# A change to a kernel

A Trainium2 kernel in Tile. Each change is traced through the code before it is run; then its result is given, and at the end why.

## The inputs

From the reference program:

~~~python
D_MODEL = 1024
BATCH = 1
SEQ = 1024
DEPTH = 2
DEC_BATCH = 8
DEC_SEQ = 1
PAST_LEN = 8192
PAGE_SIZE = 128
HEAD_DIM = 64
MIX_W = D_MODEL
GROUP_W = MIX_W // 4
N_NSA_HEADS = GROUP_W // HEAD_DIM
N_NSA_KV = 1
NSA_G = N_NSA_HEADS // N_NSA_KV
L_CMP = 32
L_SLC = 64
N_SEL = 16
WINDOW = 512
CMP_HID = 4 * HEAD_DIM
Q_BLOCK = 64
N_HG_HEADS = GROUP_W // HEAD_DIM
HG_DK = HEAD_DIM
HG_DV = HEAD_DIM
HG_CHUNK = 64
POOL_SIZES = (2, 4, 8, 16)
POOL_CH = GROUP_W // len(POOL_SIZES)
POOL_BUF = max(POOL_SIZES) - 1
N_MEM = 256
N_MEM_HEADS = 4
MEM_HD = GROUP_W // N_MEM_HEADS
ROPE_THETA = 10000.0
EPS = 1e-6
IN_WIDTHS = (N_NSA_HEADS * HEAD_DIM, 6 * N_NSA_KV * HEAD_DIM, 3 * N_NSA_HEADS,
             GROUP_W, GROUP_W, GROUP_W, GROUP_W, GROUP_W, MIX_W)
IN_W = sum(IN_WIDTHS)
kernel_name = 'hybrid_nsa_hgrn2_pool_memory_decode_step'
~~~

The reference program's inputs, by name, type and shape:

~~~text
x_prompt: float32 [1, 1024, 1024]
x_sample: float32 [8, 1, 1024]
mem_prompt: float32 [1, 256, 1024]
cache_nsa: float32 [2, 640, 128, 4, 1, 64]
cache_nsa_win: float32 [2, 8, 512, 2, 1, 64]
state_hgrn: float32 [2, 8, 4, 64, 64]
state_pool: float32 [2, 8, 15, 256]
cache_mem: float32 [2, 8, 256, 2, 4, 64]
page_table: int32 [8, 64]
norm_g: float32 [2, 1024]
w_in: float32 [2, 1024, 2956]
w_out: float32 [2, 1024, 1024]
nsa_qn: float32 [2, 64]
nsa_kn: float32 [2, 3, 64]
cmp_pe: float32 [2, 2, 32, 64]
cmp_w1: float32 [2, 2, 2048, 256]
cmp_w2: float32 [2, 2, 256, 64]
hg_lb: float32 [2, 256]
hg_on: float32 [2, 256]
pool_w: float32 [2, 4, 64, 64]
pool_scale: float32 [2, 256]
mem_norm: float32 [2, 1024]
w_mem_kv: float32 [2, 1024, 512]
mem_qn: float32 [2, 64]
mem_kn: float32 [2, 64]
~~~

## The kernel

This version passes the check below. Parts that the changes do not touch are left out, as marked.

~~~python
import math
import numpy as np
import concourse.bass as bass
import concourse.tile as tile
from concourse import mybir
from concourse.bass import ds
F32 = mybir.dt.float32
F32R = mybir.dt.float32r
BF = mybir.dt.bfloat16
I32 = mybir.dt.int32
U32 = mybir.dt.uint32
U8 = mybir.dt.uint8
# ... lines 13 to 16 left out
PSUM = bass.MemoryType.PSUM
# ... lines 18 to 33 left out
def _const_array():
    cols = {}
    parts = []
    at = 0
    def put(name, a):
# ... lines 39 to 43 left out
        parts.append(full)
# ... lines 45 to 72 left out
        same = (i[:, None] // (2 * lv)) == (i[None, :] // (2 * lv))
# ... lines 74 to 78 left out
class Lane:
    def __init__(self, pool, pre, alias=None, own=None, **tags):
        self.pool, self.pre, self.alias, self.own, self.tags = pool, pre, alias or {}, own or {}, tags
        self.at, self.use = {}, {}
    def __call__(self, tag):
        tag = self.alias.get(tag, tag)
        if tag == "h" and hasattr(self, "x"):
            return self.x("x")
        if tag in self.own:
            ps = self.own[tag][:self.use.get(tag)]
            self.at[tag] = self.at.get(tag, -1) + 1
            pool, cols, bufs = ps[self.at[tag] % len(ps)], 512, 1
        else:
            pool, (cols, bufs) = self.pool, self.tags[tag]
        return pool.tile([128, cols], F32, name=f"{self.pre}{tag}", tag=f"{self.pre}{tag}", bufs=bufs)
class Net:
# ... lines 95 to 137 left out
    def setup(self, ctx):
        tc, nc, a = self.tc, self.nc, self.a
        self.cp = ctx.enter_context(tc.tile_pool(name="const", bufs=1))
        self.dp = ctx.enter_context(tc.tile_pool(name="dram", bufs=1, space=DRAM))
        self.cst = self.cp.tile([128, NCONST], F32, name="cst")
        self.ident = self.c("ident")
        self.identr = self.cp.tile([128, 128], F32R, name="identr")
        self.mdiag = self.cp.tile([128, 128], F32R, name="mdiagr")
        self.mfar = self.cp.tile([128, 128], F32R, name="mfarr")
        self.lev = {lv: self.cp.tile([128, 128], U8, name=f"levm{lv}") for lv in LEVELS}
        self.half = self.cp.tile([128, 1], F32, name="half")
        nc.vector.memset(self.half, 0.5)
        self.ones = self.cp.tile([128, 128], F32, name="ones")
        nc.vector.memset(self.ones, 1.0)
        self.pts = self.cp.tile([1, NB * PAGES], I32, name="pts")
        self.idxc = self.cp.tile([128, L, NB * PAGES // 4], I32, name="idxc")
# ... lines 154 to 166 left out
        self.zero = self.cp.tile([128, 1], F32, name="zero")
# ... lines 168 to 197 left out
    def lane_pe(self, i0):
        return [i for i in self.nc.cur_bb.bb.instructions[i0:] if i.engine == ET.PE]
# ... lines 200 to 213 left out
        st = xp.tile([128, 4], F32, name="xst")
# ... lines 215 to 306 left out
        nc = self.nc
        w_in = self.a["w_in"][l]
        for n, m in enumerate(mts, 1 if self.steps else 0):
            c0, (kind, j) = self.MT[m]
            w = self.load_w(wp, w_in[:, c0:c0 + 128], 128, **kw)
            for c in range(3):
                ps = self.lane("x" if self.steps and 3 * n + c >= 9 and (3 * n + c) % 2 else "a")[:, :344]
                sl = slice(344 * c, 344 * c + 344)
                for k in range(KT):
                    with self.after(1.04 * (3 * n + c + k / 8 - 18) / 24):
                        self.mm3(ps, w[0][:, k], w[1][:, k], self.hTh[:, k, sl], self.hTl[:, k, sl], k == 0, k == KT - 1)
                fo = xp.tile([128, 344], F32, name="fo")
                if kind == "z":
                    th = xp.tile([128, 344], F32, name="fth")
                    nc.scalar.copy(fo, ps)
                    nc.scalar.activation(th, fo, AF.Tanh, scale=0.5)
                    nc.vector.scalar_tensor_tensor(fo, th, 1.0, fo, op0=OP.add, op1=OP.mult)
                else:
                    nc.scalar.copy(fo, ps)
                nc.sync.dma_start((self.zd if kind == "z" else self.hfd)[j][:, sl], fo)
    def headnorm(self, x, gain, pool, tag):
        nc = self.nc
        p, h = x.shape[0], x.shape[1]
        sq = pool.tile([128, h, 64], F32, name=f"{tag}sq")[:p]
        st = pool.tile([128, 3, h], F32, name=f"{tag}st")[:p]
        nc.vector.tensor_tensor(sq, x, x, op=OP.mult)
        nc.vector.tensor_reduce(st[:, 0], sq, axis=AX.X, op=OP.add)
        nc.vector.tensor_scalar(st[:, 1], st[:, 0], 1.0 / 64, EPS, op0=OP.mult, op1=OP.add)
        self.rsqrt(st[:, 2], st[:, 1], pool, f"{tag}rs")
        nc.vector.tensor_tensor(x, x, st[:, 2].unsqueeze(2).to_broadcast([p, h, 64]), op=OP.mult)
        if gain is not None:
            g = gain.unsqueeze(1).to_broadcast([p, h, 64]) if len(gain.shape) == 2 else gain
            nc.vector.tensor_tensor(x, x, g, op=OP.mult)
    def post_qkv(self, l, qkv, g, xp):
        nc, a = self.nc, self.a
        ts = slice(3 * g, 3 * g + 3)
        stq = xp.tile([128, 3, 7], F32, name="stq")
        st2 = xp.tile([128, 21], F32, name="st2")
        rsq = xp.tile([128, 21], F32, name="rsq")
        sq = xp.tile([128, 3, 4, 64], F32, name="sq", bufs=1)
        q4 = qkv[:, :, 0:256].rearrange("p t (h d) -> p t h d", d=64)
        k6 = qkv[:, :, 256:640].rearrange("p t (h two d) -> p t h two d", two=2, d=64)
        k3 = k6[:, :, :, 0]
        nc.vector.tensor_tensor(sq, q4, q4, op=OP.mult)
        nc.vector.tensor_reduce(stq[:, :, 0:4], sq, axis=AX.X, op=OP.add)
        nc.vector.tensor_tensor(sq[:, :, 0:3], k3, k3, op=OP.mult)
        nc.vector.tensor_reduce(stq[:, :, 4:7], sq[:, :, 0:3], axis=AX.X, op=OP.add)
        nc.vector.tensor_scalar(st2, stq.rearrange("p t h -> p (t h)"), 1.0 / 64, EPS, op0=OP.mult, op1=OP.add)
        self.rsqrt(rsq, st2, xp, "rsq")
        rv = rsq.rearrange("p (t h) -> p t h", h=7)
        for (x, h0, h, gain) in ((q4, 0, 4, self.qn), (k3, 4, 3, self.kn)):
            gb = gain.unsqueeze(1).to_broadcast([128, 3, h, 64])
            nc.vector.tensor_tensor(x, x, rv[:, :, h0:h0 + h].unsqueeze(3).to_broadcast([128, 3, h, 64]), op=OP.mult)
            nc.vector.tensor_tensor(x, x, gb, op=OP.mult)
            t1 = xp.tile([128, 3, 4, 32], F32, name="rp1", bufs=1)[:, :, :h]
            t2 = xp.tile([128, 3, 4, 32], F32, name="rp2", bufs=1)[:, :, :h]
            cs = self.cos[:, ts].unsqueeze(2).to_broadcast([128, 3, h, 32])
            sn = self.sin[:, ts].unsqueeze(2).to_broadcast([128, 3, h, 32])
            x1, x2 = x[:, :, :, 0:32], x[:, :, :, 32:64]
            t3 = xp.tile([128, 3, 4, 32], F32, name="rp3", bufs=1)[:, :, :h]
            nc.vector.tensor_tensor(t1, x1, cs, op=OP.mult)
            nc.vector.tensor_tensor(t2, x2, sn, op=OP.mult)
            nc.vector.tensor_tensor(t3, x2, cs, op=OP.mult)
            nc.vector.tensor_tensor(x2, x1, sn, op=OP.mult)
            nc.vector.tensor_tensor(x1, t1, t2, op=OP.subtract)
            nc.vector.tensor_tensor(x2, x2, t3, op=OP.add)
        for i in range(3 * g, 3 * g + 3):
            if i < NT:
                nc.sync.dma_start(a["o_nsa_p"][l, 0, i * 128:(i + 1) * 128].rearrange("t c o d -> t (c o d)"),
                                  qkv[:, i - 3 * g, 256:512])
                nc.sync.dma_start(self.kvd[i * 128:(i + 1) * 128], qkv[:, i - 3 * g, 256:384])
                if i >= 4:
                    nc.sync.dma_start(a["o_win_p"][l, 0, (i - 4) * 128:(i - 3) * 128].rearrange("t c o d -> t (c o d)"),
                                      qkv[:, i - 3 * g, 512:640])
            else:
                nc.sync.dma_start(a["o_nsa_s"][l, :, 0].rearrange("b c o d -> b (c o d)"), qkv[:NB, i - 3 * g, 256:512])
                nc.sync.dma_start(a["o_win_s"][l, :, WIN - 1].rearrange("b c o d -> b (c o d)"), qkv[:NB, i - 3 * g, 512:640])
            nc.sync.dma_start(self.qkvd[:, i], qkv[:, i - 3 * g, 0:640])
    def sm_unit(self, S, out, nm, sm):
        self.nc.scalar.activation(out, S, AF.Exp, bias=nm, accum_out=sm)
# ... lines 387 to 405 stand in the diff
        nc, a = self.nc, self.a
        pe = wp.tile([16, 2, 2, 64], F32, name="pe")
        peT = wp.tile([128, 2, 16], F32, name="peT")
        for t in range(2):
            for o in range(2):
                nc.sync.dma_start(pe[:, t, o], a["cmp_pe"][l, t].rearrange("(q two) d -> two q d", two=2)[o if t == 0 else 1 - o])
        ps = self.psT()
        for t in range(2):
            self.tr(ps[:, t * 16:t * 16 + 16], pe[:, t].rearrange("q o d -> q (o d)"))
        nc.vector.tensor_copy(peT.rearrange("p t q -> p (t q)"), ps[:, :32])
        return peT
    def cw2(self, l, xp, w2f):
        nc, a = self.nc, self.a
        w2 = xp.tile([128, 2, 2, 2, 64], F32R, name="w2", bufs=1)
        w2h, w2l = w2[:, :, :, 0], w2[:, :, :, 1]
        w2f = w2f.rearrange("p (t k d) -> p t k d", t=2, k=2)
        nc.sync.dma_start(w2f, a["cmp_w2"][l].rearrange("t (k p) d -> p t k d", p=128))
        self.split(w2h, w2l, w2f, 0.5)
        return w2
# ... lines 425 to 434 stand in the diff
                    nc.sync.dma_start(wf[o * 64:o * 64 + 64], src[o if t == 0 else 1 - o][:, 8 * c:8 * c + 8])
                for h in range(2):
                    hs = slice(4 * h, 4 * h + 4)
                    self.split(w1[t][c][0][:, hs], w1[t][c][1][:, hs], wf[:, hs], lo_eng=("dve", "pool")[c])
        w2 = self.cw2(l, cp["s"], cp["s"].tile([128, 256], F32, name="xs", bufs=2))
        return w1, None, w2, None, self.cbias
    def cload(self, l, u, g, xp, rb):
        nc, a = self.nc, self.a
        parts = []
        for h in range(2):
            n = 6 if h == 0 or u is None else 8
            R = xp.tile([128, 2, n, 64], F32, name=f"R{n}", tag=f"R{n}", bufs=rb if u is not None else 2)
            c1 = n // 2
            dst = R.rearrange("p a (t s) d -> p a t s d", s=c1)[:, :, :, 0:2].rearrange("p a t s d -> p a t (s d)")
            if n == 8:
                at = (u * 4 + g) * 2
                rows = a["cache_nsa"].rearrange("l p (t two) c o d -> (l p t) (two c o d)", two=2)
                for j in range(2):
                    nc.gpsimd.indirect_dma_start(R[:, j].rearrange("p c d -> p (c d)"), None, rows,
                                                 bass.IndirectOffsetOnAxis(ap=self.idxc[:, l, at + j:at + j + 1], axis=0))
            else:
                if u is not None:
                    at = u * 32 + g * 8
                    pages = []
                    for e, a0, an in ((ET.SP, 0, 2), (ET.Activation, 2, 2)):
                        _, p = nc.values_load_multi_w_load_instructions(
                            self.pts[0:1, at + a0:at + a0 + an], engines=[e], min_val=0, max_val=NPHYS - 1,
                            skip_runtime_bounds_check_because="page table entries index the cache's pages")
                        pages += p
                for j in range(4):
                    if u is not None:
                        src = a["cache_nsa"][l, ds(pages[j], 1), :, 0:2, 0, :].rearrange("o (p t) c d -> (o p) t (c d)", t=2)
                    else:
                        t0 = (4 * h + j) * 128
                        src = self.kvd[t0:t0 + 128].rearrange("(p t) d -> p t d", t=2)
                    (nc.scalar if j >= 2 else nc.sync).dma_start(dst[(j % 2) * 64:(j % 2) * 64 + 64, j // 2], src)
            Rs = R.rearrange("p a (t s) d -> p a t s d", s=3) if n == 6 else \
                R[:, :, 1:7].rearrange("p a (t s) d -> p a t s d", s=3)
            nc.vector.tensor_copy(Rs[:, :, :, 2], R[:, :, 0:2])
            parts += [(R[:, pr, c1 - 1:c1 + 1], R[:, pr, c1 + 1:c1 + 3]) for pr in range(2)]
# ... lines 475 to 488 stand in the diff
                pv = ps.rearrange("p (b r) -> p r b", r=16)
                hi = X[t][0][:, :, g * 32:g * 32 + 32]
                lo = X[t][1][:, :, g * 32:g * 32 + 32]
                nc.scalar.copy(hi, pv)
                nc.vector.tensor_tensor(lo, pv, hi.bitcast(F32), op=OP.subtract)
        return X
    def cmm(self, X, W, t):
        ps = self.lane("h")
        for q in range(16):
            w = W[0][t][q // 8]
            self.mm3(ps[:, :256], X[0][:, q], X[1][:, q], w[0][:, q % 8], w[1][:, q % 8], q == 0, q == 15)
        return ps
    def csilu(self, hid, n, bB, xp):
# ... lines 502 to 508 stand in the diff
                xs = hid[t][:32]
            else:
                nc.vector.tensor_tensor(xs[:n], hid[t][:n, :256], bB[:n, t], op=OP.add)
            nc.scalar.activation(th[:n], xs[:n], AF.Tanh, scale=0.5)
            nc.vector.scalar_tensor_tensor(xs[:n], th[:n], 1.0, xs[:n], op0=OP.add, op1=OP.mult)
            ps = self.psT()
            pv = ps[:, :256].rearrange("p (k b) -> p k b", k=2)[:, :, :n]
            for k in range(2):
                self.tr(pv[:, k], xs[:n, k * 128:k * 128 + 128])
            nc.scalar.copy(hh[:, t, :, :n], pv)
            nc.vector.tensor_tensor(hl[:, t, :, :n], pv, hh[:, t, :, :n].bitcast(F32), op=OP.subtract)
        return hh, hl
    def cout(self, hh, hl, n, W):
        w2 = W[2]
        w2h, w2l = w2[:, :, :, 0], w2[:, :, :, 1]
        pk = self.lane("h")
        for k in range(2):
            self.mm3(pk[:64, :n], w2h[:, 0, k], w2l[:, 0, k], hh[:, 0, k, :n], hl[:, 0, k, :n], k == 0, k == 1)
        mm = self.nc.tensor.matmul
        for k in range(2):
            mm(pk[:n, 128:256], hh[:, 1, k, :n], w2[:, 1, k].rearrange("p e d -> p (e d)"), start=k == 0, stop=k == 1)
            if k == 0:
                for j in range(2):
                    mm(pk[:n, 128:192], hl[:, 1, j, :n], w2h[:, 1, j], start=False, stop=False)
        return pk
    def ctail(self, l, u, hid, W, xp):
        nc = self.nc
        hh, hl = self.csilu(hid, 128, W[4], xp)
        pk = self.cout(hh, hl, 128, W)
        ko = xp.tile([64, 128], F32, name="ko")
        vo = xp.tile([128, 64], F32, name="vo")
        nc.scalar.copy(ko, pk[:64, :128])
        nc.scalar.copy(vo, pk[:, 192:256])
        nc.vector.tensor_tensor(vo, pk[:, 128:192], vo, op=OP.add)
        nc.sync.dma_start(self.kctd[l, u // 2][:, u % 2 * 128:u % 2 * 128 + 128], ko)
        nc.sync.dma_start(self.vcd[l, u], vo)
    def cprompt(self, l, wp, xp, other):
        nc, a = self.nc, self.a
        peT = self.cpe(l, wp)
        w2 = self.cw2(l, wp, wp.tile([128, 256], F32, name="w2f"))
        R = self.cload(l, None, 0, xp, 1)
        hid = []
        for t in range(2):
            X = xp.tile([128, 16, 33], F32, name="Xp")
            nc.vector.tensor_copy(X[:, :, 32], peT[:, t])
            ps = self.psT()
            for pr in range(4):
                self.tr(ps[:, pr * 128:pr * 128 + 128], R[pr][t].rearrange("p s d -> p (s d)"))
            nc.vector.tensor_tensor(X[:, :, :32], ps.rearrange("p (b r) -> p r b", r=16),
                                    peT[:, t].unsqueeze(2).to_broadcast([128, 16, 32]), op=OP.add)
            w1 = a["cmp_w1"][l, t].rearrange("(q two d) h -> two d q h", two=2, d=64)
            hp = self.lane("h")
            for c in range(4):
                wf = xp.tile([128, 4, 256], F32, name="pwf", bufs=3)
                for o in range(2):
                    nc.sync.dma_start(wf[o * 64:o * 64 + 64], w1[o if t == 0 else 1 - o][:, 4 * c:4 * c + 4])
                for q in range(4):
                    nc.tensor.matmul(hp[:33, :256], X[:, 4 * c + q], wf[:, q], start=c + q == 0, stop=c == 3 and q == 3)
                for _ in range([0, 2, 4, 6].count(4 * t + c)):
                    next(other, None)
            hs = xp.tile([33, 256], F32, name="phs")
            nc.vector.tensor_copy(hs, hp[:33, :256])
            hid.append(hs)
            pb = self.psT()
            nc.tensor.matmul(pb[:, :256], self.ones[32:33], hs[32:33], start=True, stop=True)
            nc.scalar.copy(self.cbias[:, t], pb[:, :256])
        hh, hl = self.csilu(hid, 32, None, xp)
        pk = self.cout(hh, hl, 32, (None, None, w2))
        nc.vector.tensor_copy(self.Kc.rearrange("p e s n -> p (e s n)"), self.zero.to_broadcast([128, 128]))
        for e in range(2):
            hs = slice(e * 64, e * 64 + 64)
            nc.scalar.copy(self.Kc[0:64, e, 0], pk[:64, :32])
            nc.scalar.copy(self.Kc[64:128, e, 0], pk[:64, :32])
            nc.vector.tensor_tensor(self.Kc[hs, e, 1], pk[:64, :32], self.Kc[0:64, e, 0].bitcast(F32), op=OP.subtract)
        vc = wp.tile([32, 64], F32, name="vcp")
        nc.scalar.copy(vc, pk[:32, 192:256])
        nc.vector.tensor_tensor(vc, pk[:32, 128:192], vc, op=OP.add)
        nc.vector.tensor_copy(self.VcP, self.zero.to_broadcast([128, 128]))
        nc.scalar.copy(self.VcP[:32, 0:64], vc)
        nc.vector.tensor_tensor(self.VcP[:32, 64:128], vc, self.VcP[:32, 0:64].bitcast(F32), op=OP.subtract)
# ... lines 589 to 609 left out
    def nsa_prep(self, i, KV, mcmp, wk):
# ... lines 611 to 637 left out
        cp = self.psT()[:, :256].rearrange("p (h s n) -> p h s n", s=2, n=32)
        for h in range(4):
            nc.tensor.matmul(cp[:, h], QS[:, h], self.Kc[:, h % 2].rearrange("p s n -> p (s n)"), start=True, stop=True)
        bc = [128, 4, 32]
        nc.vector.tensor_tensor(Pc, cp[:, :, 0], mcmp[:, i * 32:i * 32 + 32].unsqueeze(1).to_broadcast(bc), op=OP.add)
        nc.vector.tensor_tensor(Pc, cp[:, :, 1], Pc, op=OP.add)
        cm = wk.tile([128, 4], F32, name="cmx")
        nc.vector.tensor_reduce(cm, Pc, axis=AX.X, op=OP.max)
        nc.vector.tensor_tensor(Pc, Pc, cm.unsqueeze(2).to_broadcast(bc), op=OP.subtract)
        nc.scalar.activation(Pc, Pc, AF.Exp)
        nc.vector.tensor_reduce(cm, Pc, axis=AX.X, op=OP.add)
# ... lines 649 to 655 left out
    def nsa_unit(self, i, hp, QS, KV, Pc, wk, oT):
# ... lines 657 to 660 left out
        w0 = max(0, i - 4) * 128
        nw = nk - w0
        Pt = wk.tile([128, 2, 1664], F32, name="P")
        C = 1 if i < 4 else 2
        st = wk.tile([128, 4, 4, 2], F32, name="nst")
        nm, sm, ex, wg = [st[:, r, :, :C] for r in range(4)]
        chunks = []
        for e in range(2):
            h = 2 * hp + e
            for br in range(2):
                n = nw if br else nk
                c1 = n if C == 1 else (384 if br else 512)
                for c, (c0, m) in enumerate(((0, c1), (c1, n - c1))[:C]):
                    S = self.psS()[:, :m]
                    ks = slice(w0 * br + c0, w0 * br + c0 + m)
# ... lines 676 to 683 left out
                    nc.vector.tensor_reduce(one(nm), S, axis=AX.X, op=OP.max, negate=True)
                    p = Pt[:, e, 1024 * br + c0:1024 * br + c0 + m]
                    self.sm_unit(S, p, one(nm), one(sm))
                    chunks.append((p, one(wg)))
# ... lines 688 to 694 left out
        else:
            bc = tot.unsqueeze(2).to_broadcast([128, 4, 2])
            nc.vector.tensor_reduce(tot, nm, axis=AX.X, op=OP.min)
# ... lines 698 to 700 left out
            nc.vector.tensor_reduce(tot, sm, axis=AX.X, op=OP.add)
# ... lines 702 to 710 left out
        jobs = [(None, self.VcP)] + [(1024 + 128 * j, VS[:, w0 // 128 + j, 1]) for j in range(nw // 128)] \
# ... lines 712 to 714 left out
        for g in range(0, len(jobs), 2):
# ... lines 716 to 722 left out
            pl = wk.tile([128, 512], F32R, name="pl", bufs=2)
            n = 256 * len(pair)
            nc.scalar.copy(ph[:, :n], ps[:, :n])
            nc.vector.tensor_tensor(pl[:, :n], ps[:, :n], ph[:, :n].bitcast(F32), op=OP.subtract)
            for j, (_, V) in enumerate(pair):
                cs = slice(j * 256, j * 256 + 256)
                mm(O[:, :256], V, ph[:, cs], start=g + j == 0, stop=False)
                mm(O[:, :256], V, pl[:, cs], start=False, stop=g + j == last)
# ... lines 731 to 737 left out
    def sample_prep(self, l, pp, sp):
        nc, a = self.nc, self.a
        t = lambda name, shape, dt=F32: pp.tile(shape, dt, name=name)
        qT = self.s_qT = t("qT", [64, NB, 4])
        kTn = self.s_kTn = t("kTn", [64, 2, NB])
        self.s_R = t("R", [32, 64])
        nc.gpsimd.memset(self.s_R, 0.0)
        q = sp.tile([NB, 640], F32, name="qs")
        nc.sync.dma_start(q, self.qkvd[:NB, NT])
        ps = self.psT()
        for hp in range(2):
            self.tr(ps[:, hp * 8:hp * 8 + 8], q[:, hp * 128:hp * 128 + 128])
        self.tr(ps[:64, 16:24], q[:, 384:448])
        self.tr(ps[:64, 24:32], q[:, 512:576])
        qv = qT.rearrange("p b h -> p h b")
        pq = ps[:, 0:16].rearrange("p (hp b) -> p hp b", b=8)
        nc.vector.tensor_copy(qv[:, 0::2], pq[0:64])
        nc.vector.tensor_copy(qv[:, 1::2], pq[64:128])
        nc.vector.tensor_copy(kTn, ps[0:64, 16:32].rearrange("p (s b) -> p s b", b=8))
        nc.sync.dma_start(self.gtd, self.gates[:NB, NT].rearrange("p (h b) -> p h b", b=3))
        self.s_grp = {}
        for (b0, n) in ((0, 8),):
            nm = f"{b0}_{n}"
            r = 4 * n
            QM = t(f"QM{nm}", [128, n // 2, r])
            nc.gpsimd.memset(QM, 0.0)
            for e in range(2):
                x = QM[e * 64:e * 64 + 64]
                x = bass.AP(tensor=x.tensor, offset=x.offset + 4 * e, ap=[x.ap[0], [r + 8, n // 2], [1, 4]])
                nc.vector.tensor_copy(x, qT[:, b0 + e:b0 + n:2])
            QS = t(f"sQS{nm}", [128, n // 2, 32 + r], F32R)
            nc.vector.tensor_copy(QS[:, :, 0:r], QM)
            nc.vector.tensor_tensor(QS[:, :, 32:32 + r], QM, QS[:, :, 0:r].bitcast(F32), op=OP.subtract)
            gT = t(f"gT{nm}", [r, 3])
            nc.sync.dma_start(gT, self.gtd[b0:b0 + n].rearrange("b h r -> (b h) r"))
            vn = t(f"vn{nm}", [n, 2, 64])
            nc.sync.dma_start(vn, self.qkvd[b0:b0 + n, NT, 448:640].rearrange("b (a d) -> b a d", d=64)[:, 0::2])
            self.s_grp[(b0, n)] = QM, QS, gT, vn
    def s_softmax(self, S, P, br, sp):
        nc = self.nc
        st = sp.tile([32, 4], F32, name=f"sst{br}")[:S.shape[0]]
        nc.vector.tensor_reduce(st[:, 1:2], S, axis=AX.X, op=OP.max, negate=True)
# ... lines 780 to 783 left out
    def s_pv(self, P, ks, V, sc, sp, new=None):
# ... lines 785 to 788 left out
        at = 0
# ... lines 790 to 792 left out
        if new is not None:
# ... lines 794 to 809 left out
        nc.vector.tensor_reduce(x, t.rearrange("p b d -> p d b"), axis=AX.X, op=OP.add)
        pn = ps[:32, 448:512]
        nc.tensor.matmul(pn, self.c("sel32")[:n], x, start=True, stop=new is None)
        if new is not None:
            nc.tensor.matmul(pn, pnT, new, start=False, stop=True)
        nc.vector.scalar_tensor_tensor(self.s_R, pn, sc, self.s_R, op0=OP.mult, op1=OP.add)
    def s_tokens(self, K, V, ks, br, grp, sp):
# ... lines 817 to 828 left out
        for p in range(nb // 2):
            for S, (c0, m) in zip(Sg, cs):
                ln = sum(m)
                kh, kl = [sp.tile([128, 512], F32R, name=f"kt{x}", tag=f"kt{x}", bufs=2) for x in "hl"]
# ... lines 833 to 849 left out
        st = self.s_softmax(Ss, Ss, br, sp)
        nc.vector.tensor_tensor(st[:, 3:4], st[:, 3:4], gT[:, br:br + 1], op=OP.mult)
        self.s_pv(Ss, ks, V, st[:, 3:4], sp, vn[:, br - 1])
    def sample_window(self, l, sp):
        W = sp.tile([128, NB, 4, 128], F32, name="W")
        for b in range(NB):
            self.nc.sync.dma_start(W[:, b], self.a["cache_nsa_win"][l, b].rearrange("(c p) k o d -> p c (k o d)", p=128))
        self.s_tokens(lambda b, c, n: W.rearrange("p b c d -> p (b c d)")[:, (4 * b + c) * 128 - n:(4 * b + c) * 128 + 64], lambda c: W[:, :, c, 64:], [128] * 4, 2, (0, NB), sp)
    def sample_select(self, l, grp, sp):
# ... lines 859 to 867 left out
        for q, h in enumerate("hl"):
# ... lines 869 to 874 left out
        st = self.s_softmax(S[:r, :256], Pc, "c", sp)
# ... lines 876 to 879 left out
        nc.vector.tensor_reduce(imp, im[:nb, :256].rearrange("p (n two) -> p n two", two=2), axis=AX.X, op=OP.add)
# ... lines 881 to 902 left out
        for c in range(2):
# ... lines 904 to 908 left out
            nc.vector.tensor_reduce(hf[:, 2, cs], oh, axis=AX.X, op=OP.add)
# ... lines 910 to 969 left out
    def mem_attn(self, l, mp, wk):
# ... lines 971 to 975 left out
        for i in range(2):
# ... lines 977 to 983 left out
            for e in range(2):
                src = pk[e * 64:e * 64 + 64]
                own, oth = slice(e * 64, e * 64 + 64), slice(64 - e * 64, 128 - e * 64)
                nc.scalar.copy(MK[own, e::2, sl], src)
                nc.scalar.copy(MK[oth, e::2, sl], src)
                for hs in (own, oth):
                    nc.vector.tensor_tensor(ML[hs, e::2, sl], src, MK[own, e::2, sl].bitcast(F32), op=OP.subtract)
# ... lines 991 to 1015 left out
    def mem_unit(self, h, e, QM, MK, ML, MV, wk, oT):
# ... lines 1017 to 1025 left out
        st = wk.tile([128, 4, 2], F32, name="mst")
        nc.vector.tensor_reduce(st[:, 1], sv, axis=AX.X, op=OP.max, negate=True)
# ... lines 1028 to 1037 left out
        pl = wk.tile([128, 512], F32R, name="mpl", bufs=1)
        nc.scalar.copy(ph, ps)
        nc.vector.tensor_tensor(pl, ps, ph.bitcast(F32), op=OP.subtract)
        O = self.psA()
        for k in range(2):
            for x in (ph, pl):
                mm(O[:, :256], MV[:, k, h], x[:, k * 256:k * 256 + 256], start=k == 0 and x is ph, stop=k == 1 and x is pl)
# ... lines 1045 to 1047 left out
    def mem_sample(self, l, wk):
# ... lines 1049 to 1055 left out
        for b in range(NB):
# ... lines 1057 to 1060 left out
            nc.vector.tensor_reduce(ST[:, :, b], K.rearrange("p c (h d) -> p c h d", d=64), axis=AX.X, op=OP.add)
# ... lines 1062 to 1064 left out
        st = wk.tile([32, 4], F32, name="msst")
        P = wk.tile([32, 256], F32, name="msP")
        nc.vector.tensor_reduce(st[:, 1:2], S[:32, :256], axis=AX.X, op=OP.max, negate=True)
# ... lines 1068 to 1211 left out
    def hgrn_blocks(self, l, hp, b, t0_, q, k, G, G3, EGl, hv, S0, gB, wk):
# ... lines 1213 to 1237 left out
        for j in range(2):
            x = self.hst.pop(0)
            self.hst.append(x)
# ... lines 1241 to 1247 left out
            S.append(x)
# ... lines 1249 to 1304 left out
        st = wk.tile([128, 3, 4], F32, name="host")
        nc.gpsimd.tensor_tensor(sq, x, x, op=OP.mult)
        nc.vector.tensor_reduce(st[:, 0], sq, axis=AX.X, op=OP.add)
# ... lines 1308 to 1319 left out
    def pool_group(self, l, mp, mw):
# ... lines 1321 to 1330 left out
        for j in range(2):
            W = mw.tile([128, 128], F32, name="pw", tag="moT")
            nc.gpsimd.memset(W, 0.0)
            for e in range(2):
                nc.sync.dma_start(W[e * 64:e * 64 + 64, e * 64:e * 64 + 64], a["pool_w"][l, 2 * j + e])
# ... lines 1336 to 1376 left out
            for e in range(2):
                n = (2, 4, 8, 16)[2 * j + e] - 1
                hs = slice(e * 64, e * 64 + 64)
                nc.vector.tensor_reduce(ss[hs], sv[hs, :, 15 - n:15], axis=AX.X, op=OP.add)
            nc.vector.tensor_tensor(ss, ss, us, op=OP.add)
            nc.vector.scalar_tensor_tensor(ds_, ss, iw, us, op0=OP.mult, op1=OP.subtract)
            for c0, x in ((0, dl[:, 0:512]), (512, dl[:, 512:]), (T, ds_)):
                n = x.shape[1]
                pa = self.psA()
                mm(pa[:, :n], W, x, start=True, stop=True)
# ... lines 1387 to 1390 left out
    def ostart(self, l, wps, xp, yp, fp):
# ... lines 1392 to 1395 left out
        for k in range(KT):
            w = fp.tile([128, D], F32, name="wof", bufs=3)
            h, lo = [wps[k // 4].tile([128, D], F32R, name=f"wo{p}{k}") for p in "hl"]
            nc.sync.dma_start(w, wsrc[:, k])
            if k < 2:
                self.oy.append(self.oprep(l, k, xp, yp))
            self.split(h, lo, w, 0.5)
            self.wo[0].append(h)
            self.wo[1].append(lo)
    def oprep(self, l, i, xp, yp):
# ... lines 1406 to 1414 left out
        y = [yp.tile([128, KT, 128], F32R, name=f"oy{p}", bufs=2) for p in "hl"]
# ... lines 1416 to 1453 left out
    def stageO(self, l, xp, yp):
        nc, a = self.nc, self.a
        for i in range(NT):
# ... lines 1457 to 1463 left out
            if i + 2 < NT:
                at = self.tc.cur_priority
                self.prio(-0.5 + i / 100)
                self.oy.append(self.oprep(l, i + 2, xp, yp))
# ... lines 1468 to 1483 left out
        nc.sync.dma_start(self.kn.rearrange("p k d -> p (k d)"),
                          a["nsa_kn"][l:l + 1].rearrange("o k d -> o (k d)").to_broadcast([128, 192]))
    def run(self, stages="", layers=(0, 1)):
        from contextlib import ExitStack
        tc, nc, a = self.tc, self.nc, self.a
        pool = lambda st, name, bufs=1, **kw: st.enter_context(tc.tile_pool(name=name, bufs=bufs, reuse_waits="tile", **kw))
        bank = lambda st, name: pool(st, f"p{name}", space=PSUM)
        def begin(name):
            self.phase += 1
            self.prio(0)
        with ExitStack() as ctx:
            self.setup(ctx)
            for l in layers:
                lps, hps = ExitStack(), ExitStack()
                lp = pool(lps, f"lp{l}")
                hp = pool(hps, f"hT{l}")
                with ExitStack() as st:
                    begin(f"A{l}")
                    self.lane = Lane(bank(st, "a"), "a", t=(512, 2), a=(512, 4))
                    wp, xp = pool(st, "aw", 2), pool(st, "ax", 2)
                    with tc.tile_pool(name="an", bufs=2, reuse_waits="tile") as np_:
                        gB = np_.tile([128, D], F32, name="gB", bufs=1)
                        for i in range(NT + 1):
                            x = np_.tile([128, D], F32, name="x", bufs=2)
                            nc.sync.dma_start(x[:128 if i < NT else NB], self.xsrc(l, i))
                            if i == 0:
                                nc.sync.dma_start(gB, a["norm_g"][l:l + 1].to_broadcast([128, D]))
                                if l == 0:
                                    nc.sync.dma_start(self.cst, a["cst"][:, :NCONST])
                                self.alloc_hT(l, hp)
                            self.norm_tile(l, i, x, gB, np_)
                            if i == 1:
                                self.layer_params(l, lp)
                                if l:
                                    self.hgrn_par(l, lp)
                    if l == 0:
                        with tc.tile_pool(name="cst2", bufs=1, reuse_waits="tile") as tp:
                            self.late_setup(tp)
                    with tc.tile_pool(name="mk", bufs=1, reuse_waits="tile") as mp:
                        self.mTh = mp.tile([128, KT, 256], F32R, name="mTh")
                        self.mTl = mp.tile([128, KT, 256], F32R, name="mTl")
                        gB = xp.tile([128, D], F32, name="qkv")
                        nc.sync.dma_start(gB, a["mem_norm"][l:l + 1].to_broadcast([128, D]))
                        for i in range(2):
                            x = xp.tile([128, D], F32, name="qkv")
                            nc.sync.dma_start(x, a["mem_prompt"][0, i * 128:i * 128 + 128])
                            self.norm_T(x, 128, gB, xp, self.mTh, self.mTl, i * 128)
                        self.stageA1(l, wp, xp)
                        self.mem_kv(l, mp, wp, xp)
                        self.steps = []
                        self.prio(0.5)
                        ap = pool(st, "a2", side="right")
                        self.stageA2(l, range(1), ap, ap, cap=128, parts=4)
                with ExitStack() as st:
                    begin(f"P2{l}")
                    f = Lane(bank(st, "f"), "f", a=(512, 1), x=(512, 1))
                    m = Lane(bank(st, "m"), "m", s=(512, 2), t=(512, 3), a=(512, 1))
                    m.x = f
                    wp, xp = pool(st, "fw", 2), pool(st, "fx", 2)
                    self.lane = m
                    mp, mw, np_ = pool(st, "mem"), pool(st, "mw", 2), pool(st, "nsa", side="right")
                    self.prio(-0.5)
                    self.lane, self.steps = f, []
                    self.stageA2(l, range(1, 2), wp, xp, cap=128, parts=1, lo_eng="pool")
                    self.prio(0)
                    self.lane = m
                    i0 = len(nc.cur_bb.bb.instructions)
                    other = self.others(l, mp, mw)
                    with ExitStack() as s2:
                        self.cprompt(l, pool(s2, "cpw"), pool(s2, "cpx", 2), other)
                    nw = pool(st, "nw", 2, side="right")
                    self.nsa_prompt(l, np_, nw, other)
                    self.steps = self.lane_pe(i0)
                    self.prio(1.5)
                    self.lane = f
                    self.stageA2(l, range(2, 14), wp, xp, cap=128, parts=1)
                    for b in range(NB):
                        nc.sync.dma_start(a["o_win_s"][l, b, 0:WIN - 1].rearrange("w c o d -> w (c o d)"),
                                          a["cache_nsa_win"][l, b, 1:WIN].rearrange("w c o d -> w (c o d)"))
                hps.close()
# ... lines 1564 to 1583 stand in the diff
                        self.mem_sample(l, pool(s2, "ms", 2))
                    self.prio(1)
                    self.lane = c
                    for u in self.stageC(l, cp, 4):
                        c.use = dict(t=1) if u == 15 else {}
                with ExitStack() as st:
                    begin(f"O{l}")
                    mt = [bank(st, f"mt{j}") for j in range(2)]
                    o = Lane(bank(st, "o"), "o", a=(512, 2))
                    mt.append(bank(st, "mt2"))
                    m = Lane(bank(st, "m"), "m", own=dict(t=mt), a=(512, 1), s=(512, 2))
                    op = {k: pool(st, f"o{k}", 2 if k in "xy" else 1) for k in ('wA', 'f', 'y', 'wB', 'ss', 'x')}
                    self.prio(-0.5)
                    self.ostart(l, [op["wA"], op["wB"]], op["x"], op["y"], op["f"])
                    self.prio(1)
                    self.lane = o
                    self.stageO(l, op["x"], op["y"])
                    self.lane = m
                    self.prio(0)
                    self.sample_select(l, (0, NB), op["ss"])
                    self.sample_out(op["ss"])
                    self.prio(2)
                    self.oend(l, op["x"])
                lps.close()
_INS = ['x_prompt', 'x_sample', 'mem_prompt', 'cache_nsa', 'cache_nsa_win', 'state_hgrn', 'state_pool', 'cache_mem',
        'page_table', 'norm_g', 'w_in', 'w_out', 'nsa_qn', 'nsa_kn', 'cmp_pe', 'cmp_w1', 'cmp_w2', 'hg_lb', 'hg_on',
        'pool_w', 'pool_scale', 'mem_norm', 'w_mem_kv', 'mem_qn', 'mem_kn']
_OUTS = [('y_p', (1, T, D)), ('y_s', (NB, 1, D)), ('o_nsa_p', (L, 1, T, 4, 1, 64)), ('o_win_p', (L, 1, WIN, 2, 1, 64)),
         ('o_hgrn_p', (L, 1, 4, 64, 64)), ('o_pool_p', (L, 1, 15, 256)), ('o_mem_p', (L, 1, 256, 2, 4, 64)),
         ('o_nsa_s', (L, NB, 1, 4, 1, 64)), ('o_win_s', (L, NB, WIN, 2, 1, 64)), ('o_hgrn_s', (L, NB, 4, 64, 64)),
         ('o_pool_s', (L, NB, 15, 256))]
def kernel(**inputs):
    import concourse.bacc as bacc
    from concourse.bass_utils import run_bass_kernel_spmd
    nc = bacc.Bacc("TRN2", target_bir_lowering=False, num_devices=1)
    arrays, aps = {}, {}
    given = {n: np.ascontiguousarray(np.asarray(inputs[n])) for n in _INS}
    given["cst"] = CONST
    for name, x in given.items():
        arrays[f"in_{name}_dram"] = x
        aps[name] = nc.dram_tensor(f"in_{name}_dram", x.shape, mybir.dt.from_np(x.dtype), kind="ExternalInput").ap()
    for i, (name, shape) in enumerate(_OUTS):
        aps[name] = nc.dram_tensor(f"out_{i}_dram", shape, F32, kind="ExternalOutput").ap()
    with tile.TileContext(nc, schedule_with_timeline_sim=True) as tc:
        Net(tc, nc, aps).run()
    r = run_bass_kernel_spmd(nc, [arrays], core_ids=[0])
    return tuple(r.results[0][f"out_{i}_dram"] for i in range(len(_OUTS)))
~~~

## The check

Each version is built for the chip and then run in the instruction-level simulator with its race detector on. The run must end, and the outputs must be finite and agree with the reference within bounds. A version can fail by a data race, a semaphore race, a deadlock, NaN or inf, wrong values, a read of memory that it has not written, or a refusal by the build. The simulator fills memory that was never written with NaN and refuses most reads of bytes that still belong to an earlier tile. Tile gives a tile its slot at its first write; tiles of one tag take their slots in the order in which the code first writes them, while other ready work may be reordered; a deadlock over slots is found when the kernel is built.

## Change 1, to the kernel above

~~~diff
--- before.py
+++ after.py
@@ -387,19 +387,19 @@
     def stageC(self, l, cp, rb):
         nc = self.nc
         xp, self.cxp, self.cxn = cp["s"], [cp[f"X{n}"] for n in range(3)], 0
+        W = self.cweights(l, cp)
         R = [self.cload(l, 0, g, cp["R"], rb) for g in range(4)]
-        W = self.cweights(l, cp)
         X = self.ctrans(R)
         hid = None
         for u in range(16):
             yield u
             R = [self.cload(l, u + 1, g, cp["R"], rb) for g in range(4)] if u < 15 else None
-            new = [self.cmm(X[0], W, 0)]
+            new = [None, self.cmm(X[1], W, 1)]
             if u:
                 self.ctail(l, u - 1, hid, W, xp)
             if R:
                 nx = self.ctrans(R)
-            new.append(self.cmm(X[1], W, 1))
+            new[0] = self.cmm(X[0], W, 0)
             hid, X = new, nx
         self.ctail(l, 15, hid, W, xp)
     def cpe(self, l, wp):
@@ -425,10 +425,10 @@
     def cweights(self, l, cp):
         nc, a = self.nc, self.a
         w1 = [[[cp[f"w{t}"].tile([128, 8, 256], F32R, name=f"w1{p}{t}{c}") for p in "hl"] for c in range(2)] for t in range(2)]
-        for t in range(2):
+        for t in (1, 0):
             src = a["cmp_w1"][l, t].rearrange("(q two d) h -> two d q h", two=2, d=64)
             for c in range(2):
-                x = 2
+                x = 2 - t
                 tag = f"X{'hl'[c]}{x}"
                 wf = cp[f"X{x}"].tile([128, 8, 256], F32, name=f"st{tag}", tag=tag, bufs=1)
                 for o in range(2):
@@ -475,14 +475,14 @@
         return parts
     def ctrans(self, Rs):
         nc = self.nc
-        X = []
-        for t in range(2):
+        X = [None, None]
+        for t in (1, 0):
             n = self.cxn % 3
             self.cxn += 1
             pool = self.cxp[n]
-            X.append([pool.tile([128, 16, 128], F32R, name=f"X{p}{n}", bufs=1) for p in "hl"])
+            X[t] = [pool.tile([128, 16, 128], F32R, name=f"X{p}{n}", bufs=1) for p in "hl"]
         for g, R in enumerate(Rs):
-            for t in range(2):
+            for t in (1, 0):
                 ps = self.psT()
                 for pr in range(4):
                     self.tr(ps[:, pr * 128:pr * 128 + 128], R[pr][t].rearrange("p s d -> p (s d)"))
@@ -502,7 +502,7 @@
         nc = self.nc
         hh = xp.tile([128, 2, 2, 128], F32R, name="hh", bufs=1)
         hl = xp.tile([128, 2, 2, 128], F32R, name="hl", bufs=1)
-        for t in range(2):
+        for t in (1, 0):
             xs = xp.tile([128, 256], F32, name="xs", bufs=2)
             th = xp.tile([128, 256], F32, name="xth", bufs=2)
             if bB is None:
@@ -1564,20 +1564,18 @@
                 ns = pool(lps, "ns", side="right")
                 with ExitStack() as st:
                     begin(f"P3{l}")
-                    bk = [bank(st, f"c{n}") for n in range(5)]
-                    c = Lane(None, "c", {"a": "h"}, own=dict(t=[bk[0], bk[1], bk[3]], h=[bk[2], bk[4]]))
-                    c.use = dict(t=2, h=1)
-                    m = Lane(bank(st, "m"), "m", {"s": "a"}, t=(512, 2), a=(512, 1))
-                    cp = {n: pool(st, f"c{n}", 2 if n == "s" else 1) for n in ('w0', 'R', 'X2', 'w1', 'X0', 'X1', 's')}
+                    bk = [bank(st, f"c{n}") for n in range(8)]
+                    m = Lane(None, "m", {"s": "a"}, own=dict(t=[bk[0], bk[2]], a=[bk[1]]))
+                    c = Lane(None, "c", {"a": "h"}, own=dict(t=[bk[3], bk[4], bk[6]], h=[bk[5], bk[7]]))
+                    cp = {n: pool(st, f"c{n}", 2 if n == "s" else 1, side="right") for n in ('w0', 'X2', 'X1', 's', 'w1', 'X0', 'R')}
                     self.lane = m
                     self.prio(0)
-                    i0 = len(nc.cur_bb.bb.instructions)
-                    with ExitStack() as s2:
-                        self.sample_prep(l, ns, pool(s2, "pl"))
                     with ExitStack() as s2:
                         self.hgrn_gates(l, pool(s2, "hp"))
                     with ExitStack() as s2:
                         self.hgrn(l, pool(s2, "hg"), pool(s2, "hw", 2))
+                    with ExitStack() as s2:
+                        self.sample_prep(l, ns, pool(s2, "pl"))
                     with ExitStack() as s2:
                         self.sample_window(l, pool(s2, "sw"))
                     with ExitStack() as s2:
~~~

### Trace

1. The hunks, in order.
- `stageC` head: `cweights` moves in front of the four `cload` calls. Touches tags in `w0`, `w1`, `X1`, `X2`, `s`, `R`.
- `stageC` loop: `cmm(X[1], W, 1)` runs before `ctail` and `ctrans`, `cmm(X[0], W, 0)` after. Touches PSUM tag `ch` and X lifetimes.
- `cweights`: `t` runs (1, 0); staging tags are `Xh1`/`Xl1` for t=1 and `Xh2`/`Xl2` for t=0.
- `ctrans`: `X[t]` allocated and filled in order (1, 0). Touches tags `Xh{n}`, `Xl{n}`, `ct`.
- `csilu`: `t` runs (1, 0). Touches `xs`, `xth`, `hh`, `hl`, and is also called by `cprompt`.
- P3: eight bank pools; lane `m` owns `bk[0]`, `bk[2]` (t) and `bk[1]` (a); lane `c` owns `bk[3]`, `bk[4]`, `bk[6]` (t) and `bk[5]`, `bk[7]` (h); the initial `c.use = dict(t=2, h=1)` and `i0` go; `cp` pools are reordered with `side="right"`; `sample_prep` moves after `hgrn`.

2. PSUM space. Each own tile is `[128, 512]` fp32 with `bufs=1`, 2048 bytes per partition. The Trainium skill, PSUM — Partial Sum Buffer, gives 8 banks of 2 KiB. Before: 5 + t 2 + a 1 = 8. After: 3 + 5 = 8, each pool holding one tag. Lane `m` has `pool=None`, so any tag outside `own` would fail. The old lane knew t, a and the alias s→a only, and the new one has all three; `x` is not set on either. The count lands on the limit exactly.

3. Does `c.use` cause a bank change? The removed line only governed code before the first `yield`, because `c.use = dict(t=1) if u == 15 else {}` overwrites it. Now `use` starts as `{}`: the first `ctrans` makes 8 `psT` calls over three banks, `at` 0 to 7, banks 3, 4, 6, 3, 4, 6, 3, 4. Each `ps` is written by four `tr` and read by `nc.scalar.copy(hi, pv)` and the subtract before it is released. The body of `psT` is left out. At u=15 `ps[:1]` gives `bk[3]` alone for two `ctail` calls, four tiles in sequence, each drained by its own copy.

4. Tag `ch`, two banks, call index k gives `bk[5]` for even k and `bk[7]` for odd.
- u=0: k0 `new[1]` bk5, k1 `new[0]` bk7.
- u=1: k2 `new[1]` bk5, which still holds the old `hid[1]`. Is this a cycle? The release needs `tensor_tensor(xs[:n], hid[t][:n, :256], bB[:n, t], op=OP.add)` for t=1, traced later in `ctail`. That VectorE add needs `hid[1]`, `cbias` and an `xs` slot, none of them k2's matmuls. With `csilu` in order (1, 0) it is the first add, so bk5 frees first. k3 `pk` takes bk7 after the add for t=0, and `cout` follows both anyway. k4 `new[0]` takes bk5, held by k2's `new[1]`.

5. That k4 count needs following. From u=1 each trip makes three calls on two banks: k2 bk5 (`new[1]`), k3 bk7 (`pk`), k4 bk5 (`new[0]`). `new[1]` is read only in the next trip's `ctail`, so `new[0]` must wait for that trip's t=1 add. Both `hid` tiles of trip 1 then pass through bk5 in turn: the t=1 add of trip 2, then `cmm(X[0])` of trip 1, then the t=0 add, then k5.
- k5, trip 2 `new[1]`, is bk7, after `pk` of trip 1 is copied to `ko`, `vo`. k6 `pk` is bk5 after the t=0 add reads k4. k7 `new[0]` is bk7 after trip 3's t=1 add reads k5.
- The old code had the same counts: k2 `new[0]` bk2, k3 `pk` bk4, k4 `new[1]` bk2, with `csilu` reading t=0 first. Swapping t in `stageC` and in `csilu` together maps one pattern onto the other.

6. Does the forward wait close a cycle? k4 needs trip 2's t=1 add. That add writes an `xs` tile (`bufs=2`); the earlier two belong to trip 1's `ctail`, released by its Tanh, multiply and `tr`, whose `ct` banks were last used by trip 0's `ctrans`. That `ctrans` wrote X slots n=2 and n=0; n=0 needed `cmm(X[1])` of trip 0, which is k0. Nothing in that chain waits on k4. The two adds of one `ctail` use different `xs` slots in code order (1, 0). Had `csilu` kept (0, 1), the t=0 write would come first, need k4, and k4 would need the t=1 add; the line `for t in (1, 0):` in `csilu` removes that cycle.

7. X slots, `n = self.cxn % 3`.
- First `ctrans`: `X[1]` n=0, `X[0]` n=1.
- u=0: `nx[1]` n=2, `nx[0]` n=0. Slot 0 held `X[1]`, read by `cmm(X[1], W, 1)` earlier in the trip. `X[0]` in n=1 is untouched until its later `cmm`.
- u=1: `nx[1]` n=1 (read by k1), `nx[0]` n=2 (read by k2); live `X[0]` is n=0.
- u=14: `cxn` 30, 31 gives n=0, 1; the live `X[0]` came from `cxn` 29, n=2. No clash.
- u=15: `R` is None, `nx` keeps the tiles just read; only `hid` is used afterwards.
Trip 2's `nx[1]` takes n=0, waiting for the delayed k4; by step 6 k4 does not depend on it. Trip 2's `ctail` uses `ct` banks after trip 1's `ctrans`, which needs only k1 and k2.

8. Staging tiles in `cweights`. t=1 gives x=1, t=0 gives x=2, so four tags, one tile each, `[128, 8, 256]` fp32 = 8192 bytes, equal to `[128, 16, 128]` F32R = 8192 bytes. No growth. Does `stXh1` collide with the first `X[0]` in n=1? `cweights` now precedes `ctrans`, as it did before, so the staging write is first in tag order; it is released by `self.split(w1[t][c][0][:, hs], ...)`, which needs only the DMA and fresh `w1` tiles. `o if t == 0 else 1 - o` and `w1[t][c]` are indexed by t, so every half is written before `cmm` reads `W[0][t][q // 8]`.

9. Values. `ctrans` reads `R[pr][t]` into `X[t]`; `csilu` pairs `hid[t]` with `bB[:n, t]` and writes `hh[:, t]`; `cout` reads both halves after the loop. In `cprompt`, `xs = hid[t][:32]` uses two `phs` tiles in a `bufs=2` pool, both live, so either order is valid. `cmm` keeps `q == 0` as start on a bank it owns alone.

10. `cload` after `cweights`: R tags live in `cp["R"]`, disjoint from the weight tags. Both parts of a g are still read inside the same g trip, so `rb=4` slots turn over as before.

11. `sample_prep` moved. It writes `s_qT`, `s_kTn`, `s_R`, `s_grp`, `gtd`; the printed readers are `s_pv` and `s_tokens` under `sample_window` and `sample_select`, all later. Its reads, `qkvd` and `gates`, come from earlier phases. The bodies of `hgrn_gates` and most of `hgrn` are left out. No line printed in P3 reads `i0`.

12. SBUF. The `cp` tags keep their sizes and change side and order only; the total cannot be formed, since the `hgrn` pools are left out. No instruction gains a new operand type or engine.

13. Weighing. No printed line shows a certain fault: banks total 8, the X ring never overwrites a live tile, and indices by t agree. The riskiest new access is k4, `new[0] = self.cmm(X[0], W, 0)`, waiting on a bank freed by the next trip's t=1 add, closed by `for t in (1, 0):` in `csilu`. The open points are placement on the right side and the unseen `hgrn` code. The forecast is a pass.

Verdict before the run: it passes the check (chance of passing: 77 in 100).

### Result

The version passed the check. It also gave the right result on a Trainium2 chip.

## Why change 1 passed

A near version deadlocked:

~~~text
DeadlockException: Deadlock detected!
Tile ch_9079 (needed by I-9080, InstMatmult from kernel.py::100) is waiting for a slot of tag 'ch' (without tag= or offset=, a tile's tag is its name) of pool 'pc5' (bufs=1); all of that tag's slots are held by ch_8930.
Tile R6_9422 (needed by I-9435, InstDMACopy from kernel.py::470) is waiting for a slot of tag 'R6' (without tag= or offset=, a tile's tag is its name) of pool 'cR' (bufs=4); all of that tag's slots are held by R6_9128, R6_9152, R6_9176, R6_9200.
[cut]
~~~

From that version to this one:

~~~diff
--- before.py
+++ after.py
@@ -503,5 +503,5 @@
         hh = xp.tile([128, 2, 2, 128], F32R, name="hh", bufs=1)
         hl = xp.tile([128, 2, 2, 128], F32R, name="hl", bufs=1)
-        for t in range(2):
+        for t in (1, 0):
             xs = xp.tile([128, 256], F32, name="xs", bufs=2)
             th = xp.tile([128, 256], F32, name="xth", bufs=2)
@@ -1567,5 +1567,4 @@
                     bk = [bank(st, f"c{n}") for n in range(8)]
                     m = Lane(None, "m", {"s": "a"}, own=dict(t=[bk[0], bk[2]], a=[bk[1]]))
-                    m.use = dict(t=1)
                     c = Lane(None, "c", {"a": "h"}, own=dict(t=[bk[3], bk[4], bk[6]], h=[bk[5], bk[7]]))
                     cp = {n: pool(st, f"c{n}", 2 if n == "s" else 1, side="right") for n in ('w0', 'X2', 'X1', 's', 'w1', 'X0', 'R')}
~~~

The risk is the two-bank PSUM tag `ch` (`h=[bk[5], bk[7]]`, one slot per bank). Each trip from u=1 makes three calls, for `new[1]`, `pk` and `new[0]`, so `new[0] = self.cmm(X[0], W, 0)` lands in the bank still holding the same trip's `new[1]`. That bank frees only when the next trip's `csilu` adds `hid[1]` into an `xs` tile. The deciding rule, stated in the check, is that tiles of one tag are first written in code order.

With `for t in range(2):` in `csilu`, the t=0 `xs` write comes first and reads `hid[0]`, whose matmuls need the bank, which needs the t=1 write, which must follow the t=0 write. The near run shows this: `ch_9079`, needed by matmul I-9080, waits for pool `pc5` held by `ch_8930`, likely `new[0]` and `new[1]` of one trip. The `R6` wait likely follows from it, since `R6` slots free only through `ctrans`.

`for t in (1, 0):` puts the t=1 add first; it needs only `hid[1]`, `cbias` and an `xs` slot freed by the previous `ctail`, so the bank frees. The kernel before the change met the same reuse with t=0 first in both `stageC` and `csilu`. That line changed alone: not run.

The trace in hindsight. Steps 4 to 6 decided it: k4 on `bk[5]` waits for the next trip's t=1 add, and step 6 predicted the cycle under order (0, 1) that the near run met. A false step: step 5 ends the sequence on `bk[5]` with "then k5". By its own count k5 takes `bk[7]`, and the call that follows the t=0 add on `bk[5]` is k6, the `pk` of trip 2, as the next bullet says. The slip changes nothing in steps 6 and 7. Steps 3, 11 and 12 rested on left-out `psT` and `hgrn` bodies and an unformed SBUF total; the pass settles them.

To carry over. When a change swaps the order in which two results are produced into a PSUM ring with fewer banks than calls per trip, trace which bank each call takes, and check that the consumer loop frees the reused bank first, because its own tiles of one tag are written in code order.
